# A change to a kernel

A Trainium2 kernel in raw Bass. Each change is traced through the code before it is run; then its result is given, and at the end why.

## The inputs

From the reference program:

~~~python
D_MODEL = 2048
BATCH = 1
SEQ = 256
DEPTH = 2
N_MIXERS = 2
HEAD_DIM = 128
MIX_WIDTH = D_MODEL
N_MEM_HEADS = 4
N_MIX_HEADS = (MIX_WIDTH - N_MEM_HEADS * HEAD_DIM) // HEAD_DIM
N_KV_GROUPS = 2
HEADS_PER_GROUP = N_MIX_HEADS // N_KV_GROUPS
N_MEM = 256
Q_BLOCK = 128
CMP_LEN = 32
CMP_STRIDE = 16
CMP_HIDDEN = 2 * HEAD_DIM
SEL_BLOCK = 64
N_SEL = 16
WINDOW = 512
N_BRANCH = 3
D_FF = 5632
CONV_WIDTH = 3
ROPE_THETA = 10000.0
NORM_EPS = 1e-6
SB_COLS = 3 * N_MIX_HEADS * HEAD_DIM + N_MEM_HEADS * HEAD_DIM
NSA_COLS = (N_MIX_HEADS * HEAD_DIM + 6 * N_KV_GROUPS * HEAD_DIM
            + N_BRANCH * N_MIX_HEADS + N_MEM_HEADS * HEAD_DIM)
kernel_name = "hybrid_stickbreak_nsa_memory_convffn"
_drawn_inputs = setup_inputs
def setup_inputs(seed: int = 0) -> dict:
    key = jax.random.key(seed)
    ks = jax.random.split(key, 16)
    f32 = jnp.float32
    n_sb = len(range(0, DEPTH, N_MIXERS))
    n_nsa = len(range(1, DEPTH, N_MIXERS))
    def normal(k, shape, scale):
        return jax.random.normal(k, shape, f32) * scale
    positions = (jax.random.randint(ks[2], (BATCH, 1), 0, 4096, dtype=jnp.int32)
                 + jnp.arange(SEQ, dtype=jnp.int32)[None, :])
    return {
        "x": normal(ks[0], (BATCH, SEQ, D_MODEL), 1.0),
        "mem": normal(ks[1], (BATCH, N_MEM, D_MODEL), 1.0),
        "positions": positions,
        "norm_g": 1.0 + normal(ks[3], (DEPTH, 5, D_MODEL), 0.05),
        "w_in_sb": normal(ks[4], (n_sb, D_MODEL, SB_COLS), D_MODEL ** -0.5),
        "w_in_nsa": normal(ks[5], (n_nsa, D_MODEL, NSA_COLS), D_MODEL ** -0.5),
        "cmp_pe": normal(ks[6], (n_nsa, 2, CMP_LEN, HEAD_DIM), 0.1),
        "cmp_w1": normal(ks[7], (n_nsa, 2, CMP_LEN * HEAD_DIM, CMP_HIDDEN), (CMP_LEN * HEAD_DIM) ** -0.5),
        "cmp_w2": normal(ks[8], (n_nsa, 2, CMP_HIDDEN, HEAD_DIM), CMP_HIDDEN ** -0.5),
        "w_mem_kv": normal(ks[9], (DEPTH, D_MODEL, 2 * N_MEM_HEADS * HEAD_DIM), D_MODEL ** -0.5),
        "w_o": normal(ks[10], (DEPTH, MIX_WIDTH, D_MODEL), MIX_WIDTH ** -0.5),
        "w_ffn_gate": normal(ks[11], (DEPTH, D_MODEL, D_FF), D_MODEL ** -0.5),
        "w_ffn_up": normal(ks[12], (DEPTH, D_MODEL, D_FF), D_MODEL ** -0.5),
        "ffn_conv_w": normal(ks[13], (DEPTH, CONV_WIDTH, D_FF), CONV_WIDTH ** -0.5),
        "ffn_conv_b": normal(ks[14], (DEPTH, D_FF), 0.01),
        "w_ffn_down": normal(ks[15], (DEPTH, D_FF, D_MODEL), D_FF ** -0.5),
    }
def setup_inputs(seed=0):
    import zlib
    import numpy as np
    out = dict(_drawn_inputs(seed))
    spreads = {}
    factors = {'ffn_conv_b': 7.036}
    for name, (base, spread) in spreads.items():
        noise = np.random.default_rng([zlib.crc32(name.encode()), seed]).standard_normal(out[name].shape)
        drawn = base * np.exp(spread * noise) if base else spread * noise
        out[name] = __import__('jax').numpy.asarray(drawn.astype(out[name].dtype))
    for name, factor in factors.items():
        out[name] = (out[name] * factor).astype(out[name].dtype)
    return out
~~~

## The kernel

This version passes the check below. Parts that the changes do not touch are left out, as marked.

~~~python
from contextlib import ExitStack, contextmanager
import numpy as np
import concourse.bass as bass
from concourse import mybir
F32 = mybir.dt.float32
F32R = mybir.dt.float32r
BF16 = mybir.dt.bfloat16
I32 = mybir.dt.int32
ACT = mybir.ActivationFunctionType
ALU = mybir.AluOpType
AX_X = mybir.AxisListType.X
P = 128
T = 256
D = 2048
DT = D // P
DFF = 5632
FT = DFF // P
HEADS, MEM_HEADS, GROUPS = 12, 4, 2
# ... lines 19 to 34 left out
C_FREQ, C_SIGN, C_EPS, C_HALFPI = (4 * P + k for k in range(4))
# ... lines 36 to 38 left out
class At:
    def __init__(self, base, step=0):
        self.base, self.step = base, step
    def __call__(self, i, k=0):
        return self.base + k if i is None or not self.step else i * self.step + (self.base + k)
    def slot(self, k=0):
        return (self.base + k) % RING
    def landings(self, i, k=0):
        first = 16 * ((self.base + k) // RING + 1)
        return first if i is None or not self.step else i * (16 * self.step // RING) + first
class Slot:
    def __init__(self, prev=None, w=None, chunk=None, pieces=None, operand=None, gate=None, order=None,
                 before=(), after=(), react=(), hooks=None, pair=None):
        self.w, self.chunk, self.pieces = w, chunk, pieces
        self.c = self.n = None
        self.operand = operand
        self.prev = prev
        self.gate = gate
# ... lines 57 to 62 stand in the diff
    plan = []
    state = {"c": 0, "n": 0}
    def add(rounds, slots):
        chunks, pieces = len(slots), sum(len(s.pieces) for s in slots)
        if rounds:
            assert chunks % 2 == 0 and pieces % RING == 0
        for s in slots:
            s.c = At(state["c"], chunks if rounds else 0)
            s.n = At(state["n"], pieces if rounds else 0)
            state["c"] += 1
            state["n"] += len(s.pieces)
            s.ahead = range(LEAD if state["n"] > len(s.pieces) else 0, RING)
            s.rest = range(RING, len(s.pieces) + LEAD)
            if s.pair == "first":
# ... lines 77 to 82 stand in the diff
        plan.append((rounds, slots))
    for l in range(2):
        last = None if l == 0 else ("memv", (0, At(3)))
        k0 = Slot(w=f"mem{l}", chunk=At(0), pieces=K16, operand=f"amem{l}", prev=last)
        v0 = Slot(w=f"mem{l}", chunk=At(1), pieces=K16, operand=f"amem{l}", prev=("memk", (l, At(0))))
        if l == 0:
            k0.react, k0.gate = [("feed", 0)], ("h", 0, 0)
            v0.react = [("feed", 1)]
            k0.pair, v0.pair = "first", "second"
        else:
            k0.after, k0.react, k0.gate = [("vT", At(3))], [("feed", 2)], ("h", 1, None)
            v0.react = [("vcopy", (0, 3, At(3))), ("feed", 3)]
        add(None, [k0, v0])
        add(3, [
            Slot(w=f"mem{l}", chunk=At(2, 2), pieces=K16, operand=f"amem{l}", prev=("memv", (l, At(0, 1))),
                 after=[("vT", At(4 * l, 1))]),
            Slot(w=f"mem{l}", chunk=At(3, 2), pieces=K16, operand=f"amem{l}", prev=("memk", (l, At(1, 1))),
# ... lines 100 to 102 left out
    for g in range(MEM_HEADS):
        extra.setdefault(g + 1, ([], []))[0].append(("memA", g))
        extra.setdefault(g + 2, ([], []))[0].append(("memB", g))
        extra.setdefault(g + 2, ([], []))[1].append(("memA", g))
        extra.setdefault(g + 3, ([], []))[0].append(("memC", g))
        extra.setdefault(g + 3, ([], []))[1].append(("memB", g))
# ... lines 109 to 113 left out
        after, react = extra.get(k, ([], []))
        return ordered(after), ordered(react)[::-1]
    slots = []
    for g in range(MEM_HEADS):
        after, react = memory_steps(g)
        slots.append(Slot(w="in0", chunk=At(g), pieces=K16, operand="h", after=after, react=react,
                          prev=("memv", (1, At(3))) if g == 0 else ("qm", g - 1)))
    slots[0].after = [("vT", At(7))] + slots[0].after
    slots[0].gate, slots[0].react = ("h", 2, 1), [("feed", 4)]
    slots[1].react = [("vcopy", (1, 3, At(7)))] + slots[1].react
# ... lines 124 to 130 left out
        s.after = s.after + [("stick" + "ABC"[j], (At(0), 0))]
# ... lines 132 to 134 left out
    slots = []
    for h in range(2):
        p, q = h % 2, (h + 1) % 2
        before, this = (At(2 + h - 1, 2), q), None
# ... lines 139 to 144 left out
        s.w, s.chunk, s.pieces, s.operand = "in0", At(10 + j, 6), K16, "h"
# ... lines 146 to 149 left out
        first.gate = ("o", l)
# ... lines 151 to 153 left out
        add(7, [Slot(w=f"out{l}", chunk=At(2 + k, 2), pieces=K16, operand="o", prev=("y", (l, 1, At(1 + k, 2))))
                for k in range(2)])
    def ffn(l):
# ... lines 157 to 165 left out
        add(None, [
            Slot(w=f"down{l}", chunk=At(0), pieces=K44, operand="mid", prev=("up", (l, At(FT - 1))),
                 gate=("mid", l)),
# ... lines 169 to 180 left out
        Slot(prev=("qkv", ("v", 1)), react=[("stickC", (At(10), 0)), ("stickA", h11), ("stickB", h11), ("stickC", h11)],
             hooks={8: [("stickA", h11)], 10: [("stickB", h11)], 11: [("stickC", h11)]}),
        Slot(prev=("y", (0, 1, At(0)))))
# ... lines 184 to 189 left out
    slots = []
# ... lines 191 to 197 left out
        s.after, s.react = [], []
        slots.append(s)
    slots[0].before, slots[0].gate = [("post", 1)], ("h", 4, 3)
    slots[0].react = [("post", 1), ("feed", 6)]
    slots[0].pair, slots[1].pair = "first", "second"
# ... lines 203 to 221 left out
    for s in slots:
        mem = [x for x in s.after if x[0] in rank]
        s.after = [x for x in s.after if x[0] not in rank] + ordered(mem)
        mem = [x for x in s.react if x[0] in rank]
        s.react = [x for x in s.react if x[0] not in rank] + ordered(mem)[::-1]
# ... lines 227 to 237 left out
        Slot(prev=kinds[-1], before=[("nsaC", 9), ("nsaB", 10)],
             react=[("nsaA", 10), ("nsaB", 9), ("nsaE", 10), ("nsaC", 8), ("nsaS", 10), ("nsaB", 10), ("nsaC", 9),
                    ("nsaA", 11), ("nsaE", 11), ("nsaC", 10), ("nsaS", 11), ("nsaB", 11), ("nsaC", 11)],
             hooks={8: [("nsaC", 10), ("nsaA", 11)], 10: [("nsaB", 11), ("nsaC", 11)]}),
        Slot(prev=("y", (1, 1, At(0)))))
# ... lines 243 to 250 left out
    def done(self, ins, meanwhile=None):
        ins.then_inc(self.sem, 1)
        self.n += 1
        if meanwhile:
            meanwhile()
        self.eng.wait_ge(self.sem, self.value())
# ... lines 257 to 262 left out
class Filler:
# ... lines 264 to 268 left out
    def all(self):
        while self.left:
            self()
# ... lines 272 to 275 left out
def ends_product(s):
    return bool(s.before) and s.before[0][0] == "post"
def tiles_in(s, j):
    return s.pieces[j] if j < len(s.pieces) else PIECE
def source(s, i, j):
# ... lines 281 to 284 left out
def build(nc, A):
    with ExitStack() as ctx:
# ... lines 287 to 298 left out
        cross = sb("cross", [P, 2, T])
# ... lines 300 to 306 left out
        root = sb("root", [P, T])
        rpost = sb("rpost", [P, T])
        rx = sb("rx", [P, T])
        vtmp, rmem = acc, sq1
        with ExitStack() as over:
            sq = sb("sq", [P, 4, T], F32, over)
        with ExitStack() as over:
            gp = sb("gp", [P, T + 8], F32, over)
# ... lines 315 to 328 left out
        (_, _, _, _, qm_0, pm_0, ptm_0, q2, k2, vT2, vtok, ab, ex, ln, rl, sp, aw) = region([
            ("o_b", [P, DT, 2, T], F32R), ("memT_b", [P, DT, T], F32), ("km0_b", [P, MEM_HEADS, T], F32),
            ("vm0_b", [P, 2, MEM_HEADS, P], F32), ("qm_0", [P, MEM_HEADS, T], F32), ("pm_0", [P, 2, T], F32),
            ("ptm_0", [P, 2, T], F32), ("q2", [P, 2, T], F32), ("k2", [P, 2, T], F32), ("vT2", [P, 2, T], F32),
            ("vtok", [P, 2, P], F32), ("ab", [P, 384], F32), ("ex", [P, 384], F32), ("ln", [P, 384], F32),
            ("rl", [P, 384], F32), ("sp", [P, 384], F32), ("aw", [P, 384], F32)])
# ... lines 335 to 354 left out
        guard = sb("guard", [P, 8])
# ... lines 356 to 364 left out
        SA, SB, TA, TB, OB, XB = (bank(n) for n in ("SA", "SB", "TA", "TB", "OB", "XB"))
        landed = [sem(f"landed{k}") for k in range(RING)]
        hi_done, lo_done, piece_done = sem("hi_done"), sem("lo_done"), sem("piece_done")
        cross_done, evac_done = sem("cross_done"), sem("evac_done")
        s_gains = sem("s_gains")
        s_memq = [sem(f"s_mem{k}") for k in range(4)]
        s_x, s_small = sem("s_x"), sem("s_small")
# ... lines 372 to 374 left out
        sq_ready, sq_read = sem("sq_ready"), sem("sq_read")
        post_stat, root_ready, xn_ready = sem("post_stat"), sem("root_ready"), sem("xn_ready")
        hh_ready, h_done = sem("hh_ready"), sem("h_done")
        rpost_ready, rx_ready, yn_ready = sem("rpost_ready"), sem("rx_ready"), sem("yn_ready")
# ... lines 379 to 397 left out
        def col(c):
            return cst[:, c:c + 1]
# ... lines 400 to 403 left out
        SMALL = 16 * 3
        ROOT_S, ROOT_P = (1, 2, 4, 6, 8), (3, 5, 7, 9)
        FEEDS = [
# ... lines 407 to 412 left out
        STATS = [sum(bool(f[5]) for f in FEEDS[:k]) for k in range(len(FEEDS))]
# ... lines 414 to 419 left out
        for rounds, slots in PLAN:
# ... lines 421 to 427 left out
        def _(sp):
            def load(s, i, j):
                k = s.n.slot(j)
                if s.n.base + j >= RING:
                    sp.wait_ge(lo_done, s.n(i, j - RING + 1))
                c, off, kt = source(s, i, j)
                w = A[s.w]
                src = (w[c] if isinstance(c, int) else w[bass.ds(c, 1)].rearrange("o p k n -> (o p) k n"))
                src = src[:, off:off + kt, :].rearrange("p k n -> p (k n)")
                sp.dma_start(raw[k][:, 0:kt * P], src).then_inc(landed[k], 16)
            def layer1_loads():
                sp.wait_ge(piece_done, L0_DOWN_END)
                sp.wait_ge(s_spill, 32)
                sp.dma_start(km1b[:], A["spill_k"]).then_inc(s_l1, 16)
                sp.dma_start(vm1b[:], A["spill_v"]).then_inc(s_l1, 16)
                sp.dma_start(w2[:], A["cmp_w2"]).then_inc(s_l1, 16)
                sp.dma_start(pe[:], A["cmp_pe"]).then_inc(s_l1, 16)
                sp.dma_start(ra[:].bitcast(I32), A["positions"]).then_inc(s_l1, 16)
            def memory_quarter(q):
                sp.dma_start(memT[:, 4 * q:4 * q + 4, :], A["memT"][:, 4 * q:4 * q + 4, :]).then_inc(s_memq[q], 16)
            for rounds, slots in PLAN:
                def body(i):
                    for s in slots:
                        for j in range(len(s.pieces)):
                            load(s, i, j)
                            if s.n.base + j == 0:
                                memory_quarter(0)
# ... lines 455 to 464 stand in the diff
                else:
                    body(None)
            for j in range(DT // 2):
                sp.wait_ge(xn_ready, (3 * DT) // 2 + j + 1)
                sp.dma_start(A["out"][:, 2 * j:2 * j + 2, :], x[:, 2 * j:2 * j + 2, :]).then_inc(s_out, 16)
            sp.wait_ge(s_out, 16 * DT // 2)
        @block.tensor
        def _(pe_):
# ... lines 473 to 475 left out
            def stats(k, c):
                if (k, c) == (0, 0):
                    pe_.wait_ge(s_small, SMALL)
                pe_.wait_ge(sq_ready, DT * k + c + 1)
                mm(SB[:, T:2 * T], ones, sq[:, c % 4, :], start=c == 0, stop=c == DT - 1,
                   skip_group_check=True).then_inc(sq_read, 1)
            def post(k):
                pe_.wait_ge(acc_done, (DT - 1) * (k + 1))
                mm(SB[:, 0:T], ones, acc[:], start=True, stop=False, skip_group_check=True)
                pe_.wait_ge(yt_read, DT * (k + 1))
                mm(SB[:, 0:T], ones, sq1[:], start=False, stop=True, skip_group_check=True).then_inc(post_stat, 1)
            def transposes_of_v(s, i, u, src):
                pe_.wait_ge(evac_done, s.c(i))
                if u.base >= 1:
                    pe_.wait_ge(x_read, u(i))
                tr(XB[:, 0:P], src[:, 0:P], ident)
                tr(XB[:, P:2 * P], src[:, P:2 * P], ident).then_inc(x_written, 1)
            def stickA(s, i, a):
# ... lines 494 to 499 left out
            def stickB(s, i, a):
# ... lines 501 to 504 left out
                add(SA[:, T:T + P], neg_l, sp[:, T:T + P], False).then_inc(c_ready, 1)
            def stickC(s, i, a):
# ... lines 507 to 509 left out
                pe_.wait_ge(o_done, hd(i, 0 if hd.base == 0 else MEM_HEADS)) if hd.base else None
                add(OB[:, 0:T], vtok[:, 0, :], aw[:, 0:T], True, False)
                add(OB[:, P:T], vtok[:, 1, :], aw[:, T:T + P], False).then_inc(pv_ready, 1)
            def memA(s, i, g):
                l, k = divmod(g, MEM_HEADS)
                pe_.wait_ge(evac_done, s.c(i))
# ... lines 516 to 520 left out
            def memB(s, i, g):
# ... lines 522 to 534 left out
            def gatesT(s, i, u):
                pe_.wait_ge(evac_done, s.c(i))
# ... lines 537 to 594 left out
            def gemm(s, i):
                if s.c.base >= 2:
                    pe_.wait_ge(evac_done, s.c(i, -1))
# ... lines 598 to 605 left out
                if s.gate and s.gate[0] == "mid":
                    pe_.wait_ge(mid_done, FT * s.gate[1] + FT - 1)
                for j, kts in enumerate(s.pieces):
                    pe_.wait_ge(lo_done, s.n(i, j + 1))
                    for _ in range(kts):
# ... lines 611 to 613 left out
                        if s.gate:
                            if s.gate[0] == "h":
                                pe_.wait_ge(h_done, DT * s.gate[1] + kt + 1)
                            elif s.gate[0] == "o" and kt < HEADS:
                                pe_.wait_ge(o_done, 16 * s.gate[1] + MEM_HEADS + kt + 1)
                            elif s.gate[0] == "mid" and kt == FT - 1:
                                pe_.wait_ge(mid_done, FT * (s.gate[1] + 1))
# ... lines 621 to 633 left out
            def gemm_pair(s, i, s2):
                act = dest[s.operand]
                piece, k = 0, 0
                for half, kts in enumerate(s.pieces):
                    for kt in range(k, k + kts):
                        for b, chunk in enumerate((s, s2)):
                            if kt == k:
                                pe_.wait_ge(lo_done, s.n(i, piece + b + 1))
                            if kt == 0 and chunk.c.base >= 2:
                                pe_.wait_ge(evac_done, chunk.c(i, -1))
                            if b == 0:
                                pe_.wait_ge(h_done, DT * s.gate[1] + kt + 1)
# ... lines 646 to 655 left out
            for rounds, slots in PLAN:
                def body(i):
                    for s in slots:
                        for step, a in s.before:
                            steps[step](s, i, a)
                        if s.pair:
                            if s.pair == "first":
                                gemm_pair(s, i, slots[slots.index(s) + 1])
                        else:
                            gemm(s, i)
                        for step, a in s.after:
                            steps[step](s, i, a)
# ... lines 668 to 672 left out
            post(3)
        @block.scalar
        def _(act_):
            act = nc.scalar.activation
            me = Steps(act_, act_step)
            act_.dma_start(gains[:], A["gains"]).then_inc(s_gains, 16)
            act_.wait_ge(s_gains, 16)
            def round_piece(s, i, j):
                k, kt = s.n.slot(j), tiles_in(s, j)
                act_.wait_ge(landed[k], s.n.landings(i, j))
                if s.n.base + j >= RING:
                    act_.wait_ge(piece_done, s.n(i, j - RING + 1))
                act(hi[k][:, 0:kt * P], raw[k][:, 0:kt * P], ACT.Copy).then_inc(hi_done, 1)
            def take_cross(s, i, last_piece=None):
                n = PIECES_ALL if s is None else s.n(i, 1 if s.pair == "second" else 0)
                act_.wait_ge(piece_done, n)
                b = (s.c.base - 1) % 2 if s is not None else (CHUNKS - 1) % 2
                c = 2 * NC if s is not None and s.prev[0] == "hid" else T
                act(cross[:, b, 0:c], gb[b][:, c:2 * c], ACT.Copy).then_inc(cross_done, 1)
            def square_root(src):
                act(root[:], src, ACT.Sqrt, bias=col(C_EPS), scale=1.0 / D).then_inc(root_ready, 1)
            def feed(f, fill):
                src, l, gain, dst, tiles, squares, after = FEEDS[f]
                t = memT if src == "mem" else x
                tiles, squares = list(tiles), list(squares)
                def arrived(c):
# ... lines 699 to 705 stand in the diff
                    if n < len(tiles):
                        c = tiles[n]
                        arrived(c)
                        act(dest[dst][:, c, 0, :], t[:, c, :], ACT.Copy, scale=gains[:, l, gain, c:c + 1])\
                            .then_inc(hh_ready, 1)
                    if n < len(squares):
                        c = squares[n]
                        seen = DT * STATS[f] + c
                        arrived(c)
                        if seen >= 4:
                            act_.wait_ge(sq_read, seen - 3)
                        act(sq[:, c % 4, :], t[:, c, :], ACT.Square).then_inc(sq_ready, 1)
                    if n % 4 == 3:
# ... lines 719 to 734 stand in the diff
                hd, p = a
                act_.wait_ge(z_ready, hd(i, 1))
                me.done(act(ab[:], SA[:, 0:384], ACT.Abs, scale=SCALE))
                nc.scalar.sem_inc(abs_ready, 1)
                me.done(act(ex[:], ab[:], ACT.Exp, scale=-1.0))
                act(ln[:], ex[:], ACT.Ln, bias=1.0).then_inc(ln_ready, 1)
            def stickB(i, a):
                hd, p = a
                act_.wait_ge(c_ready, hd(i, 1))
                act(aw[:], SA[:, 0:384], ACT.Exp, scale=SCALE).then_inc(a_ready, 1)
            def memA(i, g):
                act_.wait_ge(mb_ready, g + 1)
                for t in range(2):
                    m = act(pms[g // MEM_HEADS][:, t, :], SB[:, t * T:(t + 1) * T], ACT.Exp, bias=nb[:, t:t + 1],
                            scale=SCALE, accum_out=sums[:, t:t + 1])
                    m.then_inc(me_ready, 1)
            def memB(i, g):
                act_.wait_ge(mt_ready, g + 1)
                act(ptms[g // MEM_HEADS][:].rearrange("p a t -> p (a t)"), TA[:, :], ACT.Copy).then_inc(mpt_ready, 1)
            def trig():
                act_.wait_ge(red_ready, 1)
                act(sinT[:], rb[:], ACT.Sin).then_inc(trig_ready, 1)
                me.done(act(us[:], rb[:], ACT.Abs))
                act(cosT[:], us[:], ACT.Sin, scale=-1.0, bias=col(C_HALFPI)).then_inc(trig_ready, 1)
            def blocks(a):
                k, n = a
                act_.wait_ge(blkf_ready, n)
                act(blk[k][:, :, 0, :], (blkf0, blkf1)[k][:], ACT.Copy).then_inc(blkh_ready, 1)
            def hidden(k):
                act_.wait_ge(hid_ready, k + 1)
                act(ehid[:, 0, :], hid[:, k % 2, :], ACT.Exp, scale=-1.0).then_inc(hexp_ready, 1)
            def gates():
                act_.wait_ge(x_written, 25)
                act(eg[:], XB[:, 0:T].rearrange("p (t c) -> p t c", t=2)[:, :, 0:36], ACT.Exp, scale=-1.0)\
                    .then_inc(gexp_ready, 1)
            def nsaE(i, hd):
                act_.wait_ge(nb_ready, hd + 1)
                spans = [(ps_c[:, 0, 0:NC], SA[:, 384:384 + NC]), (ps_c[:, 1, 0:NC], SA[:, 400:400 + NC]),
                         (ps_s[:, 0:P], SA[:, 0:P]), (ps_s[:, P:384], SA[:, P:384]),
                         (ps_w[:, 0:P], SB[:, 0:P]), (ps_w[:, P:384], SB[:, P:384])]
                for k, (dst, src) in enumerate(spans):
                    act(dst, src, ACT.Exp, bias=nb[:, k:k + 1], scale=SCALE, accum_out=sums[:, k:k + 1])\
                        .then_inc(ne_ready, 1)
            def nsaB(i, hd):
                act_.wait_ge(nt_ready, hd + 1)
                act(pt_s[:], TA[:, 0:384], ACT.Copy).then_inc(npt_act, 1)
            def silu(l, f, i):
# ... lines 782 to 788 stand in the diff
                def body(i):
                    for s in slots:
                        fill = Filler(round_piece, s, i)
                        feeds = any(step == "feed" for step, _ in s.react)
                        if s.prev:
                            take_cross(s, i)
                            if ends_product(s):
# ... lines 796 to 803 stand in the diff
                        if not feeds:
                            fill.all()
# ... lines 806 to 816 stand in the diff
                        body(i)
                else:
                    body(None)
            take_cross(None, None)
            last_square(3)
            post(3)
        @block.vector
        def _(dve):
            tt, ts, stt = nc.vector.tensor_tensor, nc.vector.tensor_scalar, nc.vector.scalar_tensor_tensor
            me = Steps(dve, dve_step)
            dve.wait_ge(s_gains, 16)
            def split_piece(s, i, j):
                k, kt = s.n.slot(j), tiles_in(s, j)
                dve.wait_ge(hi_done, s.n(i, j + 1))
                tt(lo[k][:, 0:kt * P], raw[k][:, 0:kt * P], hi[k][:, 0:kt * P].bitcast(F32), ALU.subtract)\
                    .then_inc(lo_done, 1)
            def split_out(dst, k, src):
                def part(n):
                    return dst[:, k, n, :] if isinstance(k, int) else \
                        dst[:, bass.ds(k, 1), n, :].rearrange("p o t -> p (o t)")
                me.done(ts(part(0), src, 1.0, None, ALU.mult))
                return tt(part(1), src, part(0).bitcast(F32), ALU.subtract)
            def take(s, i, fill):
                kind, a = s.prev if s is not None else ("y", (1, 3, At(DT - 1)))
                c = s.c(i) if s is not None else CHUNKS
# ... lines 842 to 850 stand in the diff
                    scaled(vtmp[:], rmem)
                elif kind == "qm":
                    scaled(qms[0 if s.w == "in0" else 1][:, a, :], rx)
                elif kind == "qkv":
                    scaled({"q": q2, "k": k2, "v": vT2}[a[0]][:, a[1], :], rx)
                elif kind == "v":
                    j = GROUPS * a[0] + a[1]
                    if j:
                        dve.wait_ge(x_written, 20 + j)
                    scaled(vtmp1[:], rx)
                elif kind == "vc":
                    scaled(vc[:, a, :], rx)
                elif kind == "gates":
                    scaled(gt[:], rx)
                elif kind == "rope":
# ... lines 866 to 869 left out
                    tt(ub[:], main, cr, ALU.add).then_inc(rope_in, 1)
                    half = P // 2
                    tt(us[0:half], gb[b][half:P, 0:T], cross[half:P, b, :], ALU.add).then_inc(rope_in, 1)
                    tt(us[half:P], gb[b][0:half, 0:T], cross[0:half, b, :], ALU.add).then_inc(evac_done, 1)
                elif kind == "hid":
                    me.done(tt(hid[:, a % 2, :], gb[b][:, 0:2 * NC], cross[:, b, 0:2 * NC], ALU.add), fill)
                    nc.vector.sem_inc(evac_done, 1)
                    nc.vector.sem_inc(hid_ready, 1)
                    fill.all()
                    dve.wait_ge(hexp_ready, a + 1)
                    me.done(ts(ehid[:, 1, :], ehid[:, 0, :], 1.0, None, ALU.add))
                    me.done(nc.vector.reciprocal(ehid[:, 2, :], ehid[:, 1, :]))
                    tt(hs[:, a // 2, a % 2, :], hid[:, a % 2, :], ehid[:, 2, :], ALU.mult).then_inc(hs_ready, 1)
                elif kind == "y":
# ... lines 884 to 886 left out
                    p = c.base % 2
                    if n + c.base >= 1:
                        dve.wait_ge(yt_read, cc + n)
                    me.done(tt(yt[:, p, :], main, cr, ALU.add))
                    nc.vector.sem_inc(evac_done, 1)
                    nc.vector.sem_inc(yt_ready, 1)
                    me.done(ts(one(y, cc), yt[:, p, :], gains[:, l, gain, bass.ds(cc, 1)], None, ALU.mult))
                elif kind == "gate":
# ... lines 895 to 903 stand in the diff
                    me.done(ts(cv[:, 0, :], gp[:, 0:T], tap(0), tap(3), ALU.mult, ALU.add))
                    me.done(stt(cv[:, 1, :], gp[:, 1:T + 1], tap(1), cv[:, 0, :], ALU.mult, ALU.add))
                    stt(cv[:, 2, :], gp[:, 2:T + 2], tap(2), cv[:, 1, :], ALU.mult, ALU.add).then_inc(conv_ready, 1)
                elif kind == "up":
                    l, f = a[0], a[1](i)
                    me.done(tt(up[:], main, cr, ALU.add), fill)
                    nc.vector.sem_inc(evac_done, 1)
                    fill.all()
                    dve.wait_ge(sgr_ready, f + (FT * l + 1))
                    me.done(tt(up[:], up[:], sgr[:], ALU.mult))
                    split_out(mid, f, up[:]).then_inc(mid_done, 1)
            rope_seen = [0]
            def feed(f, fill):
                src, l, gain, dst, tiles, squares, after = FEEDS[f]
                t, d = (memT if src == "mem" else x), dest[dst]
                def low(n):
                    c = tiles[n]
                    dve.wait_ge(hh_ready, FED[f] + n + 1)
                    stt(d[:, c, 1, :], t[:, c, :], gains[:, l, gain, c:c + 1], d[:, c, 0, :].bitcast(F32),
                        ALU.mult, ALU.subtract).then_inc(h_done, 1)
                for n in range(0, len(tiles), 2):
                    if after is not None:
                        add_pair(after, n // 2)
                    if n >= 2 or after is None:
                        m = n - 2 if after is not None else n
                        low(m)
                        low(m + 1)
                    if n % 4 == 2:
                        fill()
                if after is not None:
                    low(len(tiles) - 2)
# ... lines 935 to 943 stand in the diff
            def post(k):
                dve.wait_ge(root_ready, ROOT_P[k])
                me.done(nc.vector.reciprocal(rpost[:], root[:]))
                nc.vector.sem_inc(rpost_ready, 1)
                for j in range(lead(k)):
                    m = tt(pair(y, j), pair(y, j), r_pair, ALU.mult)
                me.done(m)
            def add_pair(k, j):
                if j >= lead(k):
                    dve.wait_ge(yn_ready, (DT // 2 - lead(0)) * k + j - lead(k) + 1)
                tt(pair(x, j), pair(x, j), pair(y, j), ALU.add).then_inc(xn_ready, 1)
            def vcopy(i, a):
# ... lines 956 to 958 left out
                dst = vm[l][:, :, k, :] if isinstance(k, int) else \
                    vm[l][:, :, bass.ds(k, 1), :].rearrange("p s o d -> p s (o d)")
                ts(dst, XB[:, 0:T].rearrange("p (s d) -> p s d", s=2), 1.0, None, ALU.mult).then_inc(x_read, 1)
# ... lines 962 to 966 left out
            def stickA(i, a):
# ... lines 968 to 970 left out
                nc.vector.sem_inc(x_read, 1)
                nc.vector.sem_inc(vtok_ready, 1)
# ... lines 973 to 975 left out
                stt(sp[:], ln[:], 1.0 / SCALE, rl[:], ALU.mult, ALU.add).then_inc(sp_ready, 1)
# ... lines 977 to 980 left out
            def memA(i, g):
# ... lines 982 to 984 left out
                ts(nb[:, 0:2], mxs[:, 0:2], -SCALE, None, ALU.mult).then_inc(mb_ready, 1)
# ... lines 986 to 990 left out
                nc.vector.sem_inc(mp_ready, 1)
# ... lines 992 to 994 left out
            def blocks(a):
# ... lines 996 to 998 left out
                tt(blk[k][:, :, 1, :], bf[:], blk[k][:, :, 0, :].bitcast(F32), ALU.subtract).then_inc(blk_done, 1)
            def gates():
                dve.wait_ge(gexp_ready, 1)
                nc.vector.sem_inc(x_read, 1)
                me.done(ts(eg[:], eg[:], 1.0, None, ALU.add))
                me.done(nc.vector.reciprocal(G[:].rearrange("p h b t -> p t (h b)"), eg[:]))
            def kcmp_copy():
                dve.wait_ge(x_written, 26)
                me.done(nc.vector.tensor_copy(kcmp[:].rearrange("p g c -> p (g c)"), XB[:, 0:2 * NC]))
                nc.vector.sem_inc(x_read, 1)
                nc.vector.sem_inc(cmp_ready, 1)
            def vcmp_copy():
                dve.wait_ge(x_written, 27)
                me.done(nc.vector.tensor_copy(vcmp[0:NC].rearrange("p g d -> p (g d)"), XB[0:NC, 0:T]))
                nc.vector.sem_inc(x_read, 1)
                nc.vector.sem_inc(cmp_ready, 1)
            def nsaA(i, hd):
# ... lines 1016 to 1022 left out
                ts(nb[:, 0:6], mxs[:, 0:6], GUARD, -SCALE, ALU.max, ALU.mult).then_inc(nb_ready, 1)
            def nsaS(i, hd):
                dve.wait_ge(ne_ready, 6 * hd + 6)
                me.done(ts(guard[:, 0:6], sums[:, 0:6], 1e-30, None, ALU.max))
                me.done(nc.vector.reciprocal(rs[:, 0:6], guard[:, 0:6]))
                me.done(tt(wgt[:, 0:6], rs[:, 0:6], G[:, hd, :, :].rearrange("p b t -> p (b t)"), ALU.mult))
                parts = [ps_c[:, 0, 0:NC], ps_c[:, 1, 0:NC], ps_s[:, 0:P], ps_s[:, P:384], ps_w[:, 0:P], ps_w[:, P:384]]
                for k, part in enumerate(parts):
                    m = ts(part, part, wgt[:, k:k + 1], None, ALU.mult)
# ... lines 1032 to 1039 left out
            steps = {
                "post": lambda i, a: post(a), "vcopy": vcopy, "vcopy1": vcopy1, "stickA": stickA, "stickC": stickC,
                "memA": memA, "memC": memC, "blocks": lambda i, a: blocks(a),
                "gates": lambda i, a: gates(), "kcmp": lambda i, a: kcmp_copy(), "vcmp": lambda i, a: vcmp_copy(),
                "nsaA": nsaA, "nsaS": nsaS, "nsaB": nsaB, "nsaC": nsaC}
            PER_TAKE = {"y": 2, "gate": 4, "up": 3, "memk": 1, "memv": 1, "qkv": 1}
            PER_STEP = {"stickA": 2, "stickC": 1}
            for rounds, slots in PLAN:
                def body(i):
                    for s in slots:
                        fill = Filler(split_piece, s, i)
                        feeds = any(step == "feed" for step, _ in s.react)
                        if s.prev:
                            if s.prev[0] == "gate" and i is None:
                                me.done(nc.vector.memset(gp[:, 0:2], 0.0))
                            take(s, i, (lambda: None) if feeds else fill)
                            if ends_product(s):
                                fill()
                        else:
                            fill()
                            fill()
                        if not feeds:
                            fill.all()
# ... lines 1063 to 1068 stand in the diff
                if rounds:
                    per = sum(PER_TAKE.get(s.prev[0], 0) + sum(PER_STEP.get(step, 0) for step, _ in s.react)
                              for s in slots)
                    with dve.Fori(0, rounds) as i, me.rounds(rounds, i, per):
                        body(i)
                else:
                    body(None)
            take(None, None, None)
            post(3)
# ... lines 1078 to 1080 left out
        def _(pool):
            tt = nc.gpsimd.tensor_tensor
            me = Steps(pool, pool_step)
            pool.dma_start(cst[:], A["consts"]).then_inc(s_small, 16)
            pool.dma_start(msk[:], A["masks"]).then_inc(s_small, 16)
            pool.dma_start(conv[:], A["conv"]).then_inc(s_small, 16)
            def squares(n, i, c):
                p = c.base % 2
                pool.wait_ge(yt_ready, c(i, n + 1))
                if c.base == 0:
                    me.done(tt(acc[:], yt[:, p, :], yt[:, p, :], ALU.mult))
                    nc.gpsimd.sem_inc(yt_read, 1)
                else:
                    me.done(tt(sq1[:], yt[:, p, :], yt[:, p, :], ALU.mult))
                    nc.gpsimd.sem_inc(yt_read, 1)
                    me.done(tt(acc[:], acc[:], sq1[:], ALU.add))
                nc.gpsimd.sem_inc(acc_done, 1)
# ... lines 1098 to 1103 left out
            def silu_over_rms(l, f):
                pool.wait_ge(silu_ready, f + (FT * l + 1))
                tt(sgr[:], sg[:], rx[:], ALU.mult).then_inc(sgr_ready, 1)
            def angles():
                ts = nc.gpsimd.tensor_scalar
                pool.wait_ge(s_l1, 16 * 5)
                pool.wait_ge(s_small, SMALL)
# ... lines 1111 to 1120 left out
                nc.gpsimd.sem_inc(red_ready, 1)
            def tables():
                pool.wait_ge(trig_ready, 2)
                pool.wait_ge(rx_ready, 4)
# ... lines 1125 to 1127 left out
            def windows(k):
# ... lines 1129 to 1139 left out
                nc.gpsimd.sem_inc(blkf_ready, 1)
            def rotate(k, dst):
# ... lines 1142 to 1144 left out
                tt(dst, ra[:], rb[:], ALU.add).then_inc(rope_done, 1)
            ropes = 0
            for rounds, slots in PLAN:
                if slots[0].w == "in0" and not rounds:
                    pool.wait_ge(evac_done, 16)
                    pool.wait_ge(x_read, 8)
                    pool.dma_start(A["spill_k"], km1[:]).then_inc(s_spill, 16)
                    pool.dma_start(A["spill_v"], vm1[:]).then_inc(s_spill, 16)
# ... lines 1153 to 1157 left out
                def body(i):
                    nonlocal ropes
                    for s in todo:
# ... lines 1161 to 1165 left out
                        elif s.prev[0] == "rope":
                            pool.wait_ge(evac_done, s.c(i))
                            rotate(ropes, ROPE_DEST[s.prev[1]])
                            ropes += 1
                        for step, a in s.react:
# ... lines 1171 to 1176 left out
                            elif step == "windows":
                                if a == 1:
                                    pool.wait_ge(evac_done, s.c(i))
# ... lines 1180 to 1187 left out
def kernel(x, mem, positions, norm_g, w_in_sb, w_in_nsa, cmp_pe, cmp_w1, cmp_w2, w_mem_kv, w_o,
# ... lines 1189 to 1246 left out
    A = {n: nc.dram_tensor("in_" + n, a.shape, mybir.dt.from_np(a.dtype), kind="ExternalInput").ap()
         for n, a in arrays.items()}
    A["spill_k"] = nc.dram_tensor("spill_k", (P, MEM_HEADS, T), F32, kind="Internal").ap()
    A["spill_v"] = nc.dram_tensor("spill_v", (P, 2, MEM_HEADS, P), F32, kind="Internal").ap()
    A["out"] = nc.dram_tensor("out", (P, DT, T), F32, kind="ExternalOutput").ap()
# ... lines 1252 to 1254 left out
~~~

## The check

Each version is built for the chip and then run in the instruction-level simulator with its race detector on. The run must end, and the outputs must be finite and agree with the reference within bounds. A version can fail by a data race, a semaphore race, a deadlock, NaN or inf, wrong values, a read of memory that it has not written, or a refusal by the build. The simulator fills memory that was never written with NaN and refuses most reads of bytes that still belong to an earlier tile.

## Change 1, to the kernel above

~~~diff
--- before.py
+++ after.py
@@ -57,6 +57,7 @@
         self.order = order
         self.before, self.after, self.react = before, after, react
         self.hooks = hooks or {}
+        self.source = None
         self.pair = pair
         self.ahead = self.rest = None
 def schedule():
@@ -77,6 +78,7 @@
                 s.rest = range(RING, 2 * len(s.pieces) + LEAD)
             elif s.pair == "second":
                 s.ahead = s.rest = ()
+                s.source = [a for step, a in slots[slots.index(s) - 1].react if step == "feed"][0]
         if rounds:
             state["c"] += chunks * (rounds - 1)
             state["n"] += pieces * (rounds - 1)
@@ -455,10 +457,8 @@
                             elif s.n.base + j == 1:
                                 for q in range(1, 4):
                                     memory_quarter(q)
-                        if s.w == "in1" and s.chunk(i) == 0:
+                        if s.w == "in1" and s.chunk(i) == 1:
                             layer1_loads()
-                        if s.c.base == 1:
-                            sp.dma_start(x[:], A["xT"]).then_inc(s_x, 16)
                 if rounds:
                     with sp.Fori(0, rounds) as i:
                         body(i)
@@ -699,7 +699,7 @@
                     if src == "mem":
                         act_.wait_ge(s_memq[c // 4], 16)
                     elif after is None:
-                        act_.wait_ge(s_x, 16)
+                        act_.wait_ge(s_x, 16 * 4)
                     else:
                         act_.wait_ge(xn_ready, (DT * after + c) // 2 + 1)
                 for n in range(max(len(tiles), len(squares))):
@@ -719,16 +719,20 @@
                         fill()
                 if squares:
                     fill.rest()
-                    if STATS[f] == 0:
-                        act_.wait_ge(s_small, SMALL)
-                    act_.wait_ge(sq_read, DT * (STATS[f] + 1))
-                    square_root(SB[:, T:2 * T])
+            def root_of_source(f):
+                if STATS[f] == 0:
+                    act_.wait_ge(s_small, SMALL)
+                act_.wait_ge(sq_read, DT * (STATS[f] + 1))
+                square_root(SB[:, T:2 * T])
+            def load_x(q):
+                part = slice(0, 4) if q is None else bass.ds(q * 4 + 4, 4)
+                act_.dma_start(x[:, part, :], A["xT"][:, part, :]).then_inc(s_x, 16)
             def last_square(k):
                 act_.wait_ge(yt_ready, DT * (k + 1))
                 act_.wait_ge(acc_done, (DT - 1) * (k + 1))
                 act(sq1[:], yt[:, (DT - 1) % 2, :], ACT.Square).then_inc(yt_read, 1)
+                act(guard[:, 7:8], col(C_EPS), ACT.Sqrt)
             def post(k):
-                act(guard[:, 7:8], col(C_EPS), ACT.Sqrt)
                 act_.wait_ge(post_stat, k + 1)
                 square_root(SB[:, 0:T])
             def stickA(i, a):
@@ -782,7 +786,7 @@
                 act_.wait_ge(conv_ready, FT * l + 1 + f if isinstance(f, int) else f + (FT * l + 1))
                 act(sg[:], cv[:, 2, :], ACT.Silu).then_inc(silu_ready, 1)
             steps = {
-                "post": lambda i, a: post(a), "stickA": stickA, "stickB": stickB, "memA": memA, "memB": memB,
+                "stickA": stickA, "stickB": stickB, "memA": memA, "memB": memB,
                 "trig": lambda i, a: trig(), "blocks": lambda i, a: blocks(a), "gates": lambda i, a: gates(),
                 "nsaE": nsaE, "nsaB": nsaB}
             for rounds, slots in PLAN:
@@ -796,8 +800,8 @@
                                 last_square(s.before[0][1])
                             if s.prev[0] == "up":
                                 silu(s.prev[1][0], s.prev[1][1](i), i)
-                            if ends_product(s):
-                                fill.all()
+                            if s.pair == "second":
+                                root_of_source(s.source)
                         if not s.prev:
                             fill()
                             fill()
@@ -806,11 +810,21 @@
                         if s.prev and s.prev[0] == "hid":
                             hidden(s.prev[1])
                         for step, a in s.react:
-                            if step == "feed":
+                            if step == "post":
+                                fill()
+                                post(a)
+                                fill()
+                            elif step == "feed":
                                 feed(a, fill)
+                                if FEEDS[a][5] and not s.pair:
+                                    root_of_source(a)
                             elif step in steps:
                                 steps[step](i, a)
                         fill.rest()
+                        if s.c.base == 1:
+                            load_x(None)
+                        elif s.c.base == 2:
+                            load_x(i)
                 if rounds:
                     per = 2 * sum(step == "stickA" for s in slots for step, _ in s.react)
                     with act_.Fori(0, rounds) as i, me.rounds(rounds, i, per):
@@ -842,9 +856,17 @@
                 b = ((s.c.base if s is not None else CHUNKS) - 1) % 2
                 dve.wait_ge(cross_done, c)
                 main, cr = gb[b][:, 0:T], cross[:, b, :]
+                def bank_free():
+                    nc.vector.sem_inc(evac_done, 1)
+                    rms_of_source(s.source)
+                second = s is not None and s.pair == "second"
                 def scaled(dst, r):
-                    me.done(tt(cr, main, cr, ALU.add), fill)
-                    tt(dst, cr, r[:], ALU.mult).then_inc(evac_done, 1)
+                    me.done(tt(cr, main, cr, ALU.add), None if second else fill)
+                    if second:
+                        bank_free()
+                    m = tt(dst, cr, r[:], ALU.mult)
+                    if not second:
+                        m.then_inc(evac_done, 1)
                 if kind == "memk":
                     scaled(one(km[a[0]], a[1](i)), rmem)
                 elif kind == "memv":
@@ -895,9 +917,14 @@
                     l, f = a[0], a[1](i)
                     if l == 0 and a[1].base == 0 and not a[1].step:
                         dve.wait_ge(s_spill, 32)
-                    me.done(tt(cr, main, cr, ALU.add), fill)
-                    me.done(tt(gp[:, 2:T + 2], cr, rx[:], ALU.mult), fill)
-                    nc.vector.sem_inc(evac_done, 1)
+                    if second:
+                        me.done(tt(cr, main, cr, ALU.add))
+                        bank_free()
+                        me.done(tt(gp[:, 2:T + 2], cr, rx[:], ALU.mult))
+                    else:
+                        me.done(tt(cr, main, cr, ALU.add), fill)
+                        me.done(tt(gp[:, 2:T + 2], cr, rx[:], ALU.mult), fill)
+                        nc.vector.sem_inc(evac_done, 1)
                     def tap(k):
                         return conv[:, l, f, k:k + 1] if isinstance(f, int) else \
                             conv[:, l, bass.ds(f, 1), k:k + 1].rearrange("p o k -> p (o k)")
@@ -935,9 +962,10 @@
                     low(len(tiles) - 1)
                 if squares:
                     fill.rest()
-                    dve.wait_ge(root_ready, ROOT_S[STATS[f]])
-                    me.done(nc.vector.reciprocal((rmem if src == "mem" else rx)[:], root[:]))
-                    nc.vector.sem_inc(rx_ready, 1)
+            def rms_of_source(f):
+                dve.wait_ge(root_ready, ROOT_S[STATS[f]])
+                me.done(nc.vector.reciprocal((rmem if FEEDS[f][0] == "mem" else rx)[:], root[:]))
+                nc.vector.sem_inc(rx_ready, 1)
             def pair(t, j):
                 return t[:, 2 * j:2 * j + 2, :]
             r_pair = rpost[:].rearrange("p (o t) -> p o t", o=1).broadcast_to((P, 2, T))
@@ -1063,6 +1091,8 @@
                         for step, a in s.react:
                             if step == "feed":
                                 feed(a, fill)
+                                if FEEDS[a][5] and not s.pair:
+                                    rms_of_source(a)
                             elif step in steps:
                                 steps[step](i, a)
                         fill.rest()
~~~

### Trace

1. The hunks, in order.
 - `Slot.source = None` is new. For a "second" slot, `schedule` sets it to the feed number of the slot before.
 - SP: `layer1_loads()` moves from `in1` chunk 0 to chunk 1. The single load of `x` after chunk 1 goes.
 - ACT `feed`: the `s_x` wait rises from 16 to 64. The square root leaves `feed` and becomes `root_of_source`. `load_x` is new, with four DMAs from the ACT queue. The dummy Sqrt into `guard[:, 7:8]` moves from `post` to `last_square`.
 - ACT body: `fill.all()` before a post goes, and the post is bracketed by `fill()`. The root of a pair runs in its second slot.
 - DVE `take`: `scaled` and the "gate" branch raise `evac_done` early in a second slot, then run `rms_of_source`. This touches `cross`, `rx`, `rmem`, `evac_done` and `root_ready`.
 - DVE `feed` and body: the reciprocal becomes `rms_of_source`, called directly for unpaired feeds.

2. `source`: `k0.react = [("feed", 0)]` and `k0.pair` are set before `add(None, [k0, v0])`, so `v0.source` is 0. The `in1` pair has `[("post", 1), ("feed", 6)]`, which gives 6. The name is written before it is read.

3. Loading `x`. Slot c=1 issues tiles 0:4. Slot c.base=2 lies in the three-round loop, so i=0,1,2 gives `ds(4,4)`, `ds(8,4)`, `ds(12,4)`. That is 16 tiles and 4 × 16 = 64 increments. The wait is for 64, the full total, so the Trainium skill's warning about DMAs that share one semaphore is met. ACT may issue a plain DMA (HWDGE). DVE reads `x` in `low` only after `hh_ready`, which follows ACT's wait. Closed.

4. `layer1_loads` one chunk later: can chunk 1's loads block? They wait on `lo_done` of earlier pieces. Those splits run in the first slot's `fill.rest()`, whose range is `range(RING, 2 * len(s.pieces) + LEAD)`. `piece_done >= L0_DOWN_END` asks only for pieces before the pair, whose loads SP has issued by then. The layer-1 buffers are written later than before, never earlier. Closed.

5. Order of the roots. `ROOT_S = (1, 2, 4, 6, 8)` and `ROOT_P = (3, 5, 7, 9)`. In `in1`, post(1) raises `root_ready` to 5 and the moved source root raises it to 6. Both engines keep that order. ACT rewrites `root` only after feed waits on `xn_ready`, which follow DVE's post reciprocal. Closed.

6. Can the removed `fill.all()` deadlock? ACT does `fill()`, `post`, `fill()`, then fills at n=3,7,11,15. DVE does `fill()` before its post, then fills at n=2,6,10,14. DVE's first fill needs ACT's first, which precedes the `post_stat` wait. DVE's second has ACT's second. DVE's third, at n=6, needs at most ACT at n=3, hence two added pairs, and four exist. The fourth, at n=10, needs at most ACT at n=7 and stats 0..3, whose `h_done` values are out by then. No cycle appears.

7. The dummy Sqrt writes `guard[:, 7:8]` from `col(C_EPS)`. DVE uses only columns 0:6. Closed.

8. The early `evac_done`. In the second slot DVE runs `me.done(tt(cr, main, cr, ALU.add), None)`, then `sem_inc(evac_done, 1)`, then waits on `root_ready`, takes the reciprocal, and only then runs `tt(dst, cr, r[:], ALU.mult)`. The PSUM bank `gb[b]` is indeed free at the increment, but `cr = cross[:, b, :]` is still to be read. Formerly the increment sat on the instruction that reads `cr`. Who next writes that half of `cross`, and what orders it?

9. Numbers for the first pair. Slot c=1 takes chunk 0 with b = 0. ACT next writes `cross[:, 0, :]` in slot c=3, where b = (3-1)%2 = 0, after `piece_done` covers chunk 2. PE starts chunk 2 on `evac_done >= s.c(i, -1)` = 1, which is exactly the early increment. That chain therefore no longer covers DVE's second read of `cr`.

10. Does `lo_done` order it instead, through splits of chunk 2's pieces made after that read? The piece counts decide.
 - `take_cross` for a second slot waits for `s.n(i, 1)`. In the interleaved pair, the first chunk's last piece is number 2L-1, while `s.n` is base + L. So L-1 = 1, and a K16 chunk has L = 2 pieces.
 - Rounds need 4 pieces divisible by `RING`. `ahead = range(LEAD, RING)` must not overrun 2 + LEAD. The values are left out. The six `fill()` calls around a feed suit RING = 4, which forces LEAD >= 2.
 - With RING = 2, pieces 2 and 3 would be split only in `fill.rest()` after the square loop. The loop itself needs stats from kt >= 8, so it would probably stall. RING = 4 is the reading that fits.
 - Pieces 0..3 belong to the pair and 4, 5 to chunk 2. The first slot's rest reaches 4 + LEAD, at least 6, so DVE splits 4 and 5 in slot 0, before the read in slot 1. `lo_done >= 6` says nothing about that read.

11. Other edges from DVE to ACT before slot 3.
 - ACT runs `root_of_source(0)`, then feed 1, which scales `memT` tiles and waits on `s_memq`.
 - It then runs `load_x(None)`, which waits on nothing.
 - Slot 2 runs `take_cross` on `piece_done >= 4`. With LEAD = 2 it rounds pieces 6 and 7 on `piece_done >= 3, 4`. Their loads wait on `lo_done >= 3, 4`. All of these precede DVE's read.
 - PE's "vT" step after chunk 2 does wait for `evac_done` 2, but it follows chunk 2's `piece_done` increments.
 - Lines 598 to 605 of `gemm` are left out. No printed wait orders DVE's `tt(km, cr, rmem)` before ACT's copy into `cross[:, 0, :]`.
 In time they may lie far apart, since a whole chunk of matmuls intervenes, but nothing printed orders them.

12. The same question in the FFN. If its gate/up slots form a pair, ACT's `silu` in the slot whose prev is "up" waits on `conv_ready`. DVE raises that after `gp` has been made from `cr`, so that pair is ordered.

13. The `in1` pair. Its second slot goes through `take` with a kind whose lines are left out. If a reader there waits for `evac_done >= s.c(i)`, as `transposes_of_v` and `windows` do, the early increment releases it before `dst` is written. This is a second possible race of the same cause.

14. `rmem` and `rx` are computed and completed by `me.done` before `tt(dst, cr, r)`, so no stale scale is used. Values in an ordinary schedule look right.

15. Weighing. DMA counts, root order and fills close. The fault met first is in the first memory pair: `evac_done` is released before the last read of `cross[:, 0, :]`, and ACT overwrites those bytes two chunks later through a chain that no longer includes that read. It rests on RING = 4 and LEAD >= 2, inferred from the counts. The forecast is a data race on `cross`, possibly joined by one on the destination of the `in1` pair.

Verdict before the run: it fails with a data race (chance of passing: 35 in 100).

### Result

The version failed with a data race.

~~~text
RaceCondition: Single-core race (core 0)
WRITE(cross) without proper synchronization with prior op READ(cross) which is DVE instruction #25, but this WRITE is only synchronized with DVE instructions through #23.
Prior Instruction I-7636 : DVE TensorTensor out=[dt.float32@km0_set:[[1024, 128], [1, 256]]] in=[dt.float32@cross_set:[[512, 128], [1, 256]], dt.float32@sq1_set:[[256, 128], [1, 256]]] op=AluOpType.mult 
Current Instruction I-5959 : ACT Activation wait:S[piece_done]>=R[Activation_tmp_5956] out=[dt.float32@cross_set:[[512, 128], [1, 256]]] in=[dt.float32@gemm0_set+256:[[512, 128], [1, 256]], 0, 1, 0] func=ActivationFunctionType.Copy  update:S[cross_done]++1
~~~

## Trying a fix

Steps 8, 9 and 11 found it: I-7636, DVE #25, is the multiply into `km0`; I-5959 is ACT's later copy into that `cross` half. Coverage through #23 matches the add behind `bank_free()`. The multiply must raise `evac_done`; this also cures step 13.

~~~diff
--- before.py
+++ after.py
@@ -864,8 +864,6 @@
                     me.done(tt(cr, main, cr, ALU.add), None if second else fill)
                     if second:
-                        bank_free()
-                    m = tt(dst, cr, r[:], ALU.mult)
-                    if not second:
-                        m.then_inc(evac_done, 1)
+                        rms_of_source(s.source)
+                    tt(dst, cr, r[:], ALU.mult).then_inc(evac_done, 1)
                 if kind == "memk":
                     scaled(one(km[a[0]], a[1](i)), rmem)
~~~

PE's next use of the bank, and through `piece_done` ACT's next copy, now follow the multiply. Waiting readers also find `dst` written. The count stays one per slot. The root depended on `sq_read` before any evacuation in the passing kernel too, so no cycle should arise. The "gate" branch keeps its early increment, ordered by `conv_ready`. The remaining risk is a second fault among the moved loads, roots or fills. Chance of passing: 80 in 100.

The patched version failed with a data race.

~~~text
RaceCondition: Single-core race (core 0)
WRITE(gp) without proper synchronization with prior op READ(sq) which is PE instruction #2583, but this WRITE is only synchronized with PE instructions through #2578.
Prior Instruction I-2473 :  PE Matmult wait:S[sq_ready]>=45 out=[dt.float32@SB_set+256:[[512, 128], [1, 256]]] in=[dt.float32@sq_set:[[1024, 128], [1, 256]], dt.float32@cst_set:[[516, 128], [1, 128]]] start_tensor_calc=False stop_tensor_calc=False tile_size=(128, 128) tile_position=(0, 0)  update:S[sq_read]++1
Current Instruction I-8348 : DVE Memset out=[dt.float32@gp_set:[[264, 128], [1, 2]]] mode=Const constant=0  update:S[dve_step]++1
~~~

### A second try, on top of the first

The first fault is gone; a second one, which it hid, now shows. `sq` and `gp` share bytes: `sq_ready` >= 45 is 16 * 2 + 12 + 1, the stat of tile 12, which reads `sq[:, 0, :]`. I-8348 is the memset of `gp[:, 0:2]` on those bytes. It needs PE #2583 and is covered only through #2578. Formerly DVE's `feed` waited for the root, hence for `sq_read` >= 48, before the next slot. The change moved that wait into `take` of the second slot, but `body` issues the memset before `take`. The later write of `gp[:, 2:T + 2]` already follows `rms_of_source`. The memset must follow it too, so in a second slot it moves behind `bank_free()`. This keeps the early increment, which moving the root wait ahead of `take` would delay.

~~~diff
--- before.py
+++ after.py
@@ -919,4 +919,5 @@
                         me.done(tt(cr, main, cr, ALU.add))
                         bank_free()
+                        me.done(nc.vector.memset(gp[:, 0:2], 0.0))
                         me.done(tt(gp[:, 2:T + 2], cr, rx[:], ALU.mult))
                     else:
@@ -1077,5 +1078,5 @@
                         feeds = any(step == "feed" for step, _ in s.react)
                         if s.prev:
-                            if s.prev[0] == "gate" and i is None:
+                            if s.prev[0] == "gate" and i is None and s.pair != "second":
                                 me.done(nc.vector.memset(gp[:, 0:2], 0.0))
                             take(s, i, (lambda: None) if feeds else fill)
~~~

The memset now follows `root_ready`, which ACT raises after `sq_read` has counted all 16 stats, so PE's reads are ordered. It still completes before the taps read `gp`. Second slots are unrolled, so the step count of no loop changes. Between the feed and the root wait DVE then writes only `cross` and split pieces. The remaining risk is another alias in left-out lines or a later fault still hidden. Chance of passing: 80 in 100.

The patched version passed the check.

The run confirms the two patches together; the patched version was not run on a chip. Both races are cured by order: the first by an increment on the last read, the second by a memset behind the root wait. Second slots that go through `scaled` give up the early bank release, while "gate" slots keep it. That DVE writes "only `cross` and split pieces" in between rests partly on left-out lines.

## Why change 1 failed

The first rule comes from the messages and the code: a write must be ordered after the last read of the bytes, and a semaphore covers only work before its increment. Before the change the increment sat on the multiply, which is the last read of that half of `cross`.

The second rule is the same for overlaid buffers: the bytes of `gp` may be written only after the last read that still needs the `sq` values on those bytes. Before the change the root wait at the end of DVE's `feed` protected the memset in the next slot.

The Trainium skill calls unsynchronised access a real hazard. For `cross`, a whole chunk of matmuls lies between the early increment and ACT's copy, but nothing orders DVE's read before that copy, so whether a chip would show harm is unclear and was not run.

The trace in hindsight. Steps 8, 9 and 11 decided the first race, and they hold. Step 4 misplaced its splits: with RING = 4, as step 10 infers, the loads of `in1` chunk 1 wait on `lo_done` for the last two pieces before the pair, which are split before the pair's first slot and not in that slot's `fill.rest()`; its conclusion stands. Step 10 took RING = 4 and LEAD >= 2 by inference from left-out lines; the message fits but does not print them. Step 13's doubt rested on left-out lines too; the patched version removes its ground in `scaled`.

Missed: the second race. The trace followed `cross` and the scales but did not ask which buffers are overlaid, nor what the root wait at the end of `feed` had ordered besides the reciprocal. The first patch's run showed it.

To carry over. When a change moves a semaphore increment ahead of the last instruction that it covered, list every buffer which the instructions it no longer covers still read or write, not only the PSUM bank being freed. Check what orders the next writer of each, and the next reader of each that they write. When a wait is moved later, check every access between its old and its new place that relied on it, those to overlaid buffers included.
